# A change to a kernel

A Trainium2 kernel in Tile. Each change is traced through the code before it is run; then its result is given, and at the end why.

## The inputs

From the reference program:

~~~python
D_MODEL = 1024
BATCH = 1
SEQ = 256
DEPTH = 2
N_MIXERS = 2
N_A = (DEPTH + 1) // 2
N_B = DEPTH // 2
LRU_WIDTH = D_MODEL
N_LRU_BLOCKS = 4
LRU_BLOCK = LRU_WIDTH // N_LRU_BLOCKS
CONV_WIDTH = 4
LRU_C = 8.0
A_MIN = 0.9
A_MAX = 0.999
HEAD_DIM = 64
N_HEADS = D_MODEL // HEAD_DIM
Q_BLOCK = 128
D_FF = int(math.ceil(8 * D_MODEL / 3 / 256)) * 256
RMS_EPS = 1e-6
DEPTH_2 = 1
MOBA_HEADS = 8
MOBA_HEAD_DIM = 64
MOBA_WIDTH = MOBA_HEADS * MOBA_HEAD_DIM
MOBA_BLOCK = 256
MOBA_TOPK = 3
MOBA_QCHUNK = 128
HGRN_HEADS = 4
HGRN_KDIM = 128
HGRN_VDIM = 128
HGRN_WIDTH = HGRN_HEADS * HGRN_VDIM
HGRN_CHUNK = 64
LOG_DECAY_MASK = -1e4
EXP_CLIP = 30.0
REL_BUCKETS = 32
REL_MAX_DIST = 2048
PLE_DIM = 256
NEG_INF = -1e30
IN_COLS = (MOBA_WIDTH,) * 4 + (HGRN_HEADS * HGRN_KDIM,) * 2 + (HGRN_WIDTH,) * 2 + (D_MODEL,) * 2
IN_WIDTH = sum(IN_COLS)
_drawn_inputs = setup_inputs
def setup_inputs(seed=0):
    out = dict(first_inputs(seed))
    for name, value in second_inputs(seed + 1).items():
        if name != "x":
            out[name + "_2"] = value
    return out
def setup_inputs(seed=0):
    import zlib
    import numpy as np
    out = dict(_drawn_inputs(seed))
    spreads = {}
    factors = {'lru_gate_b': 8.0,
     'q_norm_gain_2': 8.0,
     'k_norm_gain_2': 8.0,
     'hgrn_out_gain_2': 4.085,
     'rel_bias_2': 5.824}
    for name, (base, spread) in spreads.items():
        noise = np.random.default_rng([zlib.crc32(name.encode()), seed]).standard_normal(out[name].shape)
        drawn = base * np.exp(spread * noise) if base else spread * noise
        out[name] = jnp.asarray(drawn.astype(out[name].dtype))
    for name, factor in factors.items():
        out[name] = (out[name] * factor).astype(out[name].dtype)
    return out
~~~

## The kernel

This version passes the check below. Parts that the changes do not touch are left out, as marked.

~~~python
import math
from contextlib import ExitStack
import numpy as np
import concourse.bass as bass
import concourse.bacc as bacc
import concourse.tile as tile
from concourse import mybir
from concourse.bass_utils import run_bass_kernel_spmd
F32 = mybir.dt.float32
F32R = mybir.dt.float32r
I32 = mybir.dt.int32
AF = mybir.ActivationFunctionType
OP = mybir.AluOpType
AX = mybir.AxisListType
D = 1024
S = 256
FF = 2816
NJ = FF // 128
EPS = 1e-6
NEG = -1e30
N_TILES = 2128
PIECE = 8
FIRST = 32
WARM = 7
W0 = 4
DMA_0, DMA_L = 3.5, 2.0
HP = [3.6, 6.2, 9.1, 9.1]
PLAN_A = [("r", 2, 0), ("r", 3, 0), ("g", 0, 1), ("g", 1, 1), ("b", 0, 0), ("b", 1, 0), ("g", 2, 1), ("g", 3, 1),
          ("b", 2, 0), ("b", 3, 0)]
OUT_A = 2
RAW_A = 7
FFN_CAP = 12
ORDER_E = ["aq", "ak", "av", "bi", "ag", "bg", "g0", "g1", "g2", "g3", "ple"]
FFN_CALM = 96
LOG_EXP = "natural_log_exp_and_others"
N_PIECES = N_TILES // PIECE
COLS = {}
def _cols():
    at = 0
    for name, n in [("mix0", 8), ("ffn0", 8), ("mix1", 8), ("ffn1", 8), ("final", 8), ("norm2", 8),
                    ("b_in", 16), ("conv_w", 32), ("conv_b", 8), ("gate_b", 16), ("lam", 8),
                    ("b_out", 8), ("qg", 1), ("kg", 1), ("og", 4), ("lb", 4), ("relb", 8)]:
        COLS[name] = (at, n)
        at += n
    return at
N_COLS = _cols()
def _col(a):
    return np.ascontiguousarray(np.asarray(a).reshape(-1, 128).T)
def pack_params(i):
    out = np.zeros((128, N_COLS), np.float32)
    def put(name, v):
        at, n = COLS[name]
        out[:v.shape[0], at:at + n] = v
    put("mix0", _col(i["mix_norm"][0]))
    put("mix1", _col(i["mix_norm"][1]))
    put("ffn0", _col(i["ffn_norm"][0]))
    put("ffn1", _col(i["ffn_norm"][1]))
    put("final", _col(i["final_norm"]))
    put("norm2", _col(i["norm_gain_2"][0]))
    put("b_in", _col(i["lru_b_in"][0]))
    put("conv_w", np.concatenate([_col(i["lru_conv_w"][0][j]) for j in range(4)], axis=1))
    put("conv_b", _col(i["lru_conv_b"][0]))
    put("gate_b", np.concatenate([_col(i["lru_gate_b"][0][g]) for g in range(2)], axis=1))
    put("lam", _col(i["lru_lambda"][0]))
    put("b_out", _col(i["lru_b_out"][0]))
    put("qg", np.concatenate([i["q_norm_gain_2"][0]] * 2).reshape(128, 1))
    put("kg", np.concatenate([i["k_norm_gain_2"][0]] * 2).reshape(128, 1))
    put("og", _col(i["hgrn_out_gain_2"][0]))
    put("lb", _col(i["hgrn_lb_logits_2"][0]))
    put("relb", np.asarray(i["rel_bias_2"]))
    at, n = COLS["relb"]
    out[32, at:at + n] = NEG
    return out
CONST = {"ident": (0, 128), "pair": (128, 128), "negu": (256, 128), "mask": (384, 384)}
N_CONST = 768
LEVELS = [1, 2, 4, 8, 16, 32, 64]
def _bucket(n):
    if n < 16:
        return n
    return min(31, 16 + int(math.log(n / 16.0) / math.log(2048 / 16.0) * 16.0))
def make_consts():
    c = np.zeros((128, N_CONST), np.float32)
    p = np.arange(128)
    c[:, 0:128] = np.eye(128)
    c[:, 128:256] = p[:, None] // 64 == p[None, :] // 64
    c[:, 256:384] = -(p[:, None] >= p[None, :]).astype(np.float32)
    diag = np.where(p[:, None] >= p[None, :], NEG, 0.0)
    c[:, 384:512] = diag
    c[:, 640:768] = diag
    hot = np.zeros((128, 384), np.float32)
    for j in range(384):
        rel = 255 - j
        if rel >= 0:
            hot[_bucket(rel), j] = 1.0
        else:
            hot[32, j] = 1.0
    m = np.zeros((128, 7 * 64), np.int32)
    for n, b in enumerate(LEVELS):
        t = np.array([t for t in range(128) if t % (2 * b) >= b])
        m[:, n * 64:(n + 1) * 64] = (p[:, None] // (2 * b) == t[None, :] // (2 * b)) & (p[:, None] % (2 * b) < b)
    return c, hot, m
def get_weight(i, name):
    if name == "gate":
        g = np.asarray(i["lru_gate_w"][0])
        return g.reshape(2 * 4 * 256, 256)
    key, l = {"w_in": ("lru_w_in", 0), "lru_out": ("lru_w_out", 0), "qkv": ("attn_w_qkv", 0),
              "w_o": ("attn_w_o", 0), "ff_in0": ("ffn_w_in", 0), "ff_in1": ("ffn_w_in", 1),
              "ff_out0": ("ffn_w_out", 0), "ff_out1": ("ffn_w_out", 1), "w_in2": ("w_in_2", 0),
              "up_a": ("w_up_a_2", 0), "up_b": ("w_up_b_2", 0), "out2": ("w_out_2", 0),
              "ple": ("w_ple_2", 0), "pleg": ("w_ple_gate_2", 0)}[name]
    return np.asarray(i[key][l])
def pack_weights(i, order):
    assert len(order) == N_TILES
    out = np.empty((N_PIECES, 128, PIECE, 128), np.float32)
    for name in {o[0] for o in order}:
        w = get_weight(i, name)
        w4 = w.reshape(w.shape[0] // 128, 128, w.shape[1] // 128, 128)
        at = [n for n, o in enumerate(order) if o[0] == name]
        for n in at:
            _, k, m = order[n]
            out[n // PIECE, :, n % PIECE, :] = w4[k, :, m, :]
    return out.reshape(N_PIECES, 128, PIECE * 128)
TABLES = {"exp": (AF.Exp, AF.Tanh), "sigmoid": (AF.Sigmoid, AF.Tanh), "sqrt": (AF.Sqrt,), "silu": (AF.Silu,),
          "gelu": (AF.Gelu_apprx_tanh,), "ln": (AF.Ln,), LOG_EXP: (AF.Exp, AF.Ln)}
class Fut:
    def __init__(self, **kw):
        self.t = None
        self.__dict__.update(kw)
class Avail:
    def __init__(self, tag, n):
        self.tag, self.n = tag, n
class Bank:
    def __init__(self, t, tag):
        self.t, self.tag, self.fresh = t, tag, True
    def start(self):
        f, self.fresh = self.fresh, False
        return f
class Run:
# ... lines 139 to 141 left out
    MIN_AHEAD = 16
    CALM = 24
    def __init__(self, nc, tc, ctx, io):
        self.nc, self.tc, self.io = nc, tc, io
        self.sb = ctx.enter_context(tc.tile_pool(name="sb", bufs=1))
        self.ps = ctx.enter_context(tc.tile_pool(name="ps", bufs=1, space=bass.MemoryType.PSUM))
        self.dr = ctx.enter_context(tc.tile_pool(name="dr", bufs=1, space=bass.MemoryType.DRAM))
        self.order, self.pos = [], 0
        self.raw, self.wt = {}, {}
        self.prepped = 0
        self.direct = set()
        self.dma_next, self.dma_t = 0, DMA_0
        self.raw_ready = {}
# ... lines 155 to 163 left out
    def _free(self, ap):
        n = 1
        for s in ap.shape[1:]:
            n *= s
        return n
    def _v(self, ns):
        self.v_t = max(self.v_t, self.pe_t) + ns / 1e3
        return self.v_t + 0.1
    def _a(self, ns):
        self.a_t = max(self.a_t, self.pe_t) + ns / 1e3
        return self.a_t + 0.1
    def tt(self, out, a, b, op):
        self.nc.vector.tensor_tensor(out, a, b, op)
        return self._v((self._free(out) + 66) / 0.96)
    def stt(self, out, a, s, b, op0, op1):
        self.nc.vector.scalar_tensor_tensor(out, a, s, b, op0=op0, op1=op1)
        return self._v((self._free(out) + 66) / 0.96)
    def ts(self, out, a, s1, s2, op0, op1=None, psum=False):
        if op1 is None:
            self.nc.vector.tensor_scalar(out, a, s1, None, op0=op0)
        else:
            self.nc.vector.tensor_scalar(out, a, s1, s2, op0=op0, op1=op1)
        return self._v((self._free(out) / (1 if psum else 2) + 66) / 0.96)
    def cp(self, out, a, psum=False):
        self.nc.vector.tensor_copy(out, a)
        return self._v((self._free(out) / (1 if psum else 2) + 66) / 0.96)
    def ms(self, out, v):
        self.nc.vector.memset(out, v)
        return self._v((self._free(out) / 2 + 30) / 0.96)
    def act(self, out, a, f, bias=0.0, scale=1.0, accum=None):
        kw = {} if accum is None else {"accum_out": accum}
        if f == AF.Copy:
            self.nc.scalar.activation(out, a, f, scale=scale, **kw)
        else:
            self.nc.scalar.activation(out, a, f, bias=bias, scale=scale, **kw)
        for name, fs in TABLES.items():
            if f in fs and f not in TABLES[self.table]:
                self.table = name
                self._a(1283)
                break
        x = 93 * (not isinstance(bias, float)) + 93 * (not isinstance(scale, float))
        return self._a(self._free(out) / 1.2 + 94 + x)
    def table_set(self, name):
        if self.table != name:
            self.nc.scalar.preload_act_table_set(name)
            self._a(1283)
        self.table = name
    def mm(self, out, l, r, start, stop, beside=False):
        self.nc.tensor.matmul(out, l, r, start=start, stop=stop, skip_group_check=True)
        n, m = self._free(out), self._free(l)
        if not beside:
            self.pe_t += max(n / 2400, m / 1200) + 0.0025 if l.dtype == F32R else 2 * max(n / 1200, m / 1200) + 0.005
    def big(self, name, shape=(128, 4, 256), dt=F32):
        self.n += 1
        return self.sb.tile(list(shape), dt, name=f"{name}_{self.n}", tag="big", bufs=self.BIG_BUFS)
    BIG_BUFS = 46
    def one(self, name, shape, dt=F32):
        return self.sb.tile(list(shape), dt, name=name, tag=name, bufs=1)
    def small(self, name, n):
        self.n += 1
        return self.sb.tile([128, n], F32, name=f"{name}_{self.n}", tag=f"small{n}", bufs=8 if n < 64 else 1)
    def bank(self, tag):
        while self.bank_live[tag] >= 4:
            self.advance("bank " + tag)
        self.bank_live[tag] += 1
        self.bank_free[tag].sort()
        t = self.bank_free[tag].pop(0)
        if not self.in_task:
            self.wait_to(t, "bank " + tag)
        self.n += 1
        return Bank(self.ps.tile([128, 512], F32, name=f"{tag}_{self.n}", tag=tag, bufs=4), tag)
    def free(self, b, t):
        self.bank_live[b.tag] -= 1
        self.bank_free[b.tag].append(t)
    in_task = False
    def spawn(self, gen, at=None):
        self.tasks.append([gen, self.pe_t if at is None else at])
    def _ready(self, w):
        if isinstance(w, Fut):
            return self._ready(w.t) if w.t is not None else None
        if isinstance(w, Avail):
            f = sorted(self.bank_free[w.tag])
            return f[w.n - 1] if len(f) >= w.n else None
        if isinstance(w, (list, tuple)):
            r = [self._ready(x) for x in w]
            return None if None in r else max(r, default=0.0)
        return w
    def _step(self, task):
        self.in_task = True
        try:
            w = next(task[0])
            task[1] = w
        except StopIteration:
            self.tasks.remove(task)
        self.in_task = False
# ... lines 259 to 271 left out
    def advance(self, why):
        assert not self.in_task, why
        r = [(self._ready(t[1]), n) for n, t in enumerate(self.tasks)]
        r = [x for x in r if x[0] is not None]
        assert r, f"stuck: {why}"
        t, n = min(r)
        self.wait_to(t, why)
        self._step(self.tasks[n])
    def wait_to(self, t, why):
        if t > self.pe_t + 1e-9:
            self.stalls.append((self.pe_t, t - self.pe_t, why))
            self.pe_t = t
    def need(self, fut, why):
        while self._ready(fut) is None:
            self.advance(why)
        self.wait_to(self._ready(fut) + 0.06, why)
    def flush(self):
        while self.tasks:
            self.advance("flush")
    def load(self, p):
# ... lines 292 to 299 left out
        if p >= self.raw_cap:
            self.dma_t = max(self.dma_t, sorted(self.raw_done_t)[p - self.raw_cap])
        self.dma_t += 1.46
        self.raw_ready[p] = self.dma_t + DMA_L
# ... lines 304 to 306 left out
    def load_ahead(self):
        while self.dma_next < N_PIECES and self.dma_next < self.raw_done + self.raw_cap:
            self.load(self.dma_next)
            self.dma_next += 1
    HALF = 4
    def skip(self):
        while self.prepped // PIECE in self.direct:
            self.prepped += PIECE
    def prep(self):
        self.skip()
        p, o = divmod(self.prepped, PIECE)
        self.load_ahead()
        if o == 0:
            self.wt[p] = (self.big("wh", [128, PIECE * 128], F32R), self.big("wl", [128, PIECE * 128], F32R), {})
        wh, wl, when = self.wt[p]
        c = slice(o * 128, (o + self.HALF) * 128)
        raw = self.raw[p]
        if self.raw_ready[p] > max(self.a_t, self.pe_t):
            self.a_t = self.raw_ready[p]
        a = self.round(wh[:, c], raw[:, c])
        self.v_t = max(self.v_t, a)
        v = self.tt(wl[:, c], raw[:, c], wh[:, c].bitcast(F32), OP.subtract)
        for i in range(o, o + self.HALF):
            when[i] = v
        self.prepped += self.HALF
        if self.prepped % PIECE == 0:
            self.drop_raw(p, v)
    def drop_raw(self, p, t):
        del self.raw[p]
        self.raw_done += 1
        self.raw_done_t.append(t)
        self.load_ahead()
    def gemm32(self, bank, sl, name, k, m, x, stop):
        self.need(x.whole, f"{name} {k}")
        self.order.append((name, k, m))
        p, o = divmod(self.pos, PIECE)
        self.wait_to(self.raw_ready[p], "raw weights")
        self.pos += 1
        self.mm(bank.t[:, sl * 256:(sl + 1) * 256], self.raw[p][:, o * 128:(o + 1) * 128], x.whole.v, bank.start(), stop)
        if o == PIECE - 1:
            self.drop_raw(p, self.pe_t)
        self.tick()
    def prep_ahead(self):
        while True:
            self.skip()
            if self.prepped >= N_TILES:
                return
            ahead = self.prepped - self.pos
            p, o = divmod(self.prepped, PIECE)
            if o == 0 and len(self.wt) >= self.wcap or p >= self.dma_next:
                return
            if ahead >= self.MIN_AHEAD:
                if self.raw_ready.get(p, 1e9) > self.pe_t:
                    return
                if self.v_t > self.pe_t + 0.3 or self.a_t > self.pe_t + 0.3:
                    return
                if ahead >= self.CALM and any((self._ready(t[1]) or 1e9) < self.pe_t + 0.6 for t in self.tasks):
                    return
            self.prep()
    def tick(self):
        self.poll()
        self.prep_ahead()
    def weight(self, name, k, m, cnt=1):
        for i in range(cnt):
            self.order.append((name, k, m + i))
        while self.prepped < self.pos + cnt:
            self.prep()
        p, o = divmod(self.pos, PIECE)
        assert o + cnt <= PIECE
        wh, wl, when = self.wt[p]
        self.wait_to(max(when[i] for i in range(o, o + cnt)), "weights")
        self.pos += cnt
        if self.pos % PIECE == 0:
            del self.wt[p]
        c = slice(o * 128, (o + cnt) * 128)
        return wh[:, c], wl[:, c]
    def gemm(self, bank, sl, name, k, m, x, stop):
        if self.pos // PIECE in self.direct:
            return self.gemm32(bank, sl, name, k, m, x, stop)
        self.need(x, f"{name} {k}")
        wh, wl = self.weight(name, k, m)
        out = bank.t[:, sl * 256:(sl + 1) * 256]
        self.mm(out, wh, x.hi, bank.start(), False)
        self.mm(out, wh, x.lo, False, False)
        self.mm(out, wl, x.hi, False, stop)
        self.tick()
    def gemm_t(self, banks, name, k, m, x, stop):
        self.need(x, f"{name} {k}")
        wh, wl = self.weight(name, k, m, 4)
        for t, b in enumerate(banks):
            s = slice(128 * t, 128 * t + 128)
            self.mm(b.t, x.hi[:, s], wh, b.start(), False)
            self.mm(b.t, x.lo[:, s], wh, False, False)
            self.mm(b.t, x.hi[:, s], wl, False, stop)
            self.tick()
    def round(self, out, a):
        if max(self.a_t, self.pe_t) > max(self.v_t, self.pe_t) + self.LEAN:
            return self.cp(out, a)
        return self.act(out, a, AF.Copy)
    LEAN = -0.15
    def split(self, src, hi, lo):
        t = self.round(hi, src)
        yield t
        t = self.tt(lo, src, hi.bitcast(F32), OP.subtract)
        return t
    def rsqrt(self, y, a, tmp):
        yi = y.bitcast(I32)
        self.ts(yi, a.bitcast(I32), 1, None, OP.logical_shift_right)
        self.ts(yi, yi, -1.0, float(0x5F3759DF), OP.mult, OP.add)
        for n in range(3):
            self.tt(tmp, y, y, OP.mult)
            self.stt(tmp, tmp, -0.5, a, OP.mult, OP.mult)
            t = self.stt(y, tmp, 1.5, y, OP.add, OP.mult) + 0.1
        self.v_t += 0.8
        return t + 0.8
    def row(self, out, col):
        self.mm(out, col, self.ident, True, True)
def build(r, stop_at=None):
    nc, io = r.nc, r.io
    sb = r.sb
    prm = r.one("prm", [128, N_COLS])
    h = r.one("h", [128, 8, 256])
    cst = r.one("cst", [128, N_CONST])
    hot = r.big("hot", [128, 384])
    msk = r.one("msk", [128, 448], I32)
    nc.scalar.preload_act_table_set("exp_and_others")
    def pc(name, n=0, cnt=1):
        at, _ = COLS[name]
        return prm[:, at + n:at + n + cnt]
    at = FIRST // PIECE
    r.direct = set(range(at))
    for step, n, whole in PLAN_A:
        size = 1 if step == "g" else 2
        if whole:
            r.direct |= set(range(at, at + size))
        at += size
    r.direct |= set(range(at, at + OUT_A))
    r.raw_cap = RAW_A
    ones128 = r.one("ones128", [128, 128])
    nc.vector.memset(ones128, 1.0)
    warm = r.bank("g")
    for n in range(WARM):
        nc.tensor.matmul(warm.t[:, 0:128], ones128, ones128, start=True, stop=True)
    r.free(warm, 0.0)
    nc.sync.dma_start(prm, io["params"])
    nc.sync.dma_start(h[:, 0:1], io["x"][:, 0:1])
    r.after_load = {0: [(io["x"][:, 1:2], h[:, 1:2]), (io["x"][:, 2:4], h[:, 2:4])], 1: [(io["x"][:, 4:8], h[:, 4:8])], 3: [(io["consts"], cst)],
                    20: [(io["hot"], hot)], 24: [(io["masks"], msk)]}
    r.load_ahead()
    def cc(name):
        at, n = CONST[name]
        return cst[:, at:at + n]
    r.ident = cc("ident")
    ones = ones128[:, 0:1]
    der = r.one("der", [128, 64])
    negb, cb, sp8n, sp8, g12, oml = (der[:, 0:8], der[:, 8:16], der[:, 16:24], der[:, 24:32], der[:, 32:40],
                                     der[:, 40:44])
    lbv = der[:, 44:48]
    relb33 = prm[0:33, COLS["relb"][0]:COLS["relb"][0] + 8]
    fut = lambda **kw: Fut(**kw)
    hp = [Fut(t=t) for t in HP]
    class Norm:
        def __init__(self, gain, extra=None, first=False):
            self.full = [r.big("xf") for _ in range(2)] if first else None
            self.gain, self.extra = gain, extra
            self.x = [Fut() for _ in range(8)]
            self.s = Fut()
            self.pairs = [Fut() for _ in range(4)]
            self.q = None
            self.hi = [r.big("xh", dt=F32R) for _ in range(2)]
# ... lines 477 to 480 left out
            for x in self.x:
                x.whole = Fut()
        def pair(self, p, src, dep):
            yield dep
            if self.full is not None:
                for c in (2 * p, 2 * p + 1):
                    x = self.x[c]
# ... lines 488 to 492 left out
                    x.t = r.tt(x.lo, f, x.hi.bitcast(F32), OP.subtract)
            for c in (2 * p, 2 * p + 1) if self.full is None else ():
                g = self.gain[:, c:c + 1]
                a = r.act(self.x[c].hi, src[:, c], AF.Copy, scale=g)
                yield a
                self.x[c].t = r.stt(self.x[c].lo, src[:, c], g, self.x[c].hi.bitcast(F32), OP.mult, OP.subtract)
            if self.q is None:
                self.q = r.big("ssq")
                self.qt = None
            first = self.qt is None
            self.qt = 0.0
            if self.extra is None:
                sq = self.q[:, 0:2] if first else r.big("sq")[:, 0:2]
                a = r.act(sq, src[:, 2 * p:2 * p + 2], AF.Square)
                if not first:
                    yield a
                    a = r.tt(self.q[:, 0:2], self.q[:, 0:2], sq, OP.add)
            else:
                sq = self.q if first else r.big("sq")
# ... lines 512 to 515 left out
                if not first:
                    yield a
                    a = r.tt(self.q, self.q, sq, OP.add)
            self.pairs[p].t = a
        def stats(self, bank, want_row2=False):
            yield self.pairs
            yield max(f.t for f in self.pairs) + 0.06
            b = bank.t
            n = 1 if self.extra is None else 2
            col = b[:, 0:2 * n]
            for v in range(n):
                for i in range(2):
                    for c in range(2):
                        r.mm(col[:, 2 * v + i:2 * v + i + 1], self.q[:, 2 * v + c, 128 * i:128 * i + 128], ones,
                             bank.start(), c == 1)
            yield r.pe_t + 0.2
            a = r.small("na", 4)
            y = r.small("ny", 4)
            tmp = r.small("nt", 4)
            t = r.ts(a[:, 0:2 * n], col, 1.0 / D, EPS if n == 1 else None, OP.mult, OP.add if n == 1 else None,
                     psum=True)
            if n == 2:
                t = r.ts(a[:, 0:2], a[:, 0:2], EPS, None, OP.add)
            yield t
            yield r.rsqrt(y[:, 0:2], a[:, 0:2], tmp[:, 0:2])
            self.col = y[:, 0:2]
            if n == 2:
                r.tt(a[:, 2:4], a[:, 2:4], y[:, 0:2], OP.mult)
                r.tt(a[:, 2:4], a[:, 2:4], y[:, 0:2], OP.mult)
                yield r.ts(a[:, 2:4], a[:, 2:4], EPS, None, OP.add)
                yield r.rsqrt(y[:, 2:4], a[:, 2:4], tmp[:, 2:4])
                t = r.tt(y[:, 2:4], y[:, 2:4], y[:, 0:2], OP.mult)
# ... lines 548 to 550 left out
            S_ = r.sb.tile([128, 2, 256], F32, name=f"S_{r.n}", tag="S", bufs=2)
# ... lines 552 to 557 left out
            t = r.act(S_[:, 0:n], b[:, 0:256 * n].rearrange("p (a b) -> p a b", b=256), AF.Copy)
            r.free(bank, t)
            self.S = S_[:, n - 1]
            self.S1 = S_[:, 0]
            yield t
            self.s.t = t
    def bc2(ap):
        return ap[:, None, :].to_broadcast([128, 2, 256])
    def start_norm(norm, src, deps):
        for p in range(4):
            r.spawn(norm.pair(p, src, deps[p]))
    def v2(bank):
        return bank.t.rearrange("p (a b) -> p a b", b=256)
    def tail(banks, name, ks, xs, on_bank):
        def part(b, kk, last):
            for k in kk:
                for c in range(2):
                    r.gemm(banks[b], c, name, k, 2 * b + c, xs[k], last and k == kk[-1])
        part(0, ks[:-1], False)
        for b in range(4):
            if b < 3:
                part(b + 1, ks[:-1], False)
            part(b, ks[-1:], True)
            on_bank(b)
    def setup():
        yield 5.0
        P = nc.gpsimd
        P.tensor_scalar(negb, pc("b_in", 8, 8), -1.0, None, op0=OP.mult)
        P.tensor_tensor(cb, pc("conv_w", 0, 8), pc("conv_w", 8, 8), OP.add)
        P.tensor_tensor(cb, cb, pc("conv_w", 16, 8), OP.add)
        P.tensor_tensor(cb, cb, pc("conv_w", 24, 8), OP.add)
        P.tensor_tensor(cb, cb, pc("b_in", 8, 8), OP.mult)
        P.tensor_tensor(cb, cb, pc("conv_b", 0, 8), OP.add)
        P.tensor_tensor(g12, pc("final", 0, 8), pc("norm2", 0, 8), OP.mult)
        yield 14.0
        w, e, s, q = (r.small("sp", 8) for _ in range(4))
        lam = pc("lam", 0, 8)
        r.act(w, lam, AF.Abs)
        r.act(e, w, AF.Exp, scale=-1.0)
        t = r.act(w, lam, AF.Relu, scale=-1.0)
        P.tensor_scalar(s, e, 2.0, None, op0=OP.add)
        yield t + 1.0
        nc.vector.reciprocal(s, s)
        r._v(100)
        P.tensor_tensor(s, s, e, OP.mult)
        P.tensor_tensor(q, s, s, OP.mult)
        P.tensor_scalar(e, q, 1.0 / 19, 1.0 / 17, op0=OP.mult, op1=OP.add)
        for n in (15, 13, 11, 9, 7, 5, 3, 1):
            P.tensor_tensor(e, e, q, OP.mult)
            P.tensor_scalar(e, e, 1.0 / n, None, op0=OP.add)
        P.tensor_tensor(e, e, s, OP.mult)
        P.tensor_scalar(e, e, 2.0, None, op0=OP.mult)
        P.tensor_tensor(w, w, e, OP.add)
        P.tensor_scalar(sp8, w, 8.0, None, op0=OP.mult)
        P.tensor_scalar(sp8n, w, -8.0, None, op0=OP.mult)
        spf.t = r.pe_t + 4.0
        yield spf.t
    def setup2():
        yield 60.0
        lg = pc("lb", 0, 4)
        t4 = r.small("lb", 4)
        z4 = r.small("lb", 4)
        yield r.tt(t4, lg, lg, OP.subtract)
        yield r.act(t4, t4, AF.Exp)
        nc.vector.reciprocal(z4, t4)
        r.tt(t4, t4, z4, OP.mult)
        r.tt(lbv, t4, t4, OP.subtract)
        yield r.ts(oml, lbv, -1.0, 1.0, OP.mult, OP.add)
        for nm, dst in (("negu", negu), ("mask", maskr), ("ident", identr)):
            yield r.act(dst, cc(nm), AF.Copy)
        yield r.ts(negones, ones128, -1.0, None, OP.mult)
        consts2.t = r.v_t
    def setup_bias():
        yield [62.0, Avail("g", 1)]
        b = r.bank("g")
        r.mm(b.t[0:8, 0:384], relb33, hot[0:33, :], True, True)
        yield r.pe_t + 0.2
        v8 = r.big("v8", [128, 384])
        t = r.cp(v8[0:8], b.t[0:8, 0:384], psum=True)
        r.free(b, t)
        yield t
        nc.gpsimd.dma_start(vrev, v8[0:8])
    spf, consts2 = Fut(), Fut()
    negu = r.one("negu", [128, 128], F32R)
    negones = r.one("negones", [128, 128], F32R)
    maskr = r.one("maskr", [128, 384], F32R)
    identr = r.one("identr", [128, 128], F32R)
    vrev = r.dr.tile([8, 384], F32, name="vrev")
    norm = Norm(pc("mix0", 0, 8), first=True)
    start_norm(norm, h, hp)
    r.spawn(setup())
    r.spawn(setup2())
    r.spawn(setup_bias())
    r.spawn(norm.stats(r.bank("acc")))
    rec = [r.big("rec") for _ in range(2)]
    whole_gates = all(w for a, n, w in PLAN_A if a == "g")
    rech = rec if whole_gates else [r.big("rech", dt=F32R) for _ in range(2)]
    recl = rec if whole_gates else [r.big("recl", dt=F32R) for _ in range(2)]
    recx = [Fut(hi=rech[c // 4][:, c % 4], lo=recl[c // 4][:, c % 4], whole=Fut(v=rec[c // 4][:, c % 4]))
            for c in range(8)]
    parted = [p for p in range(4) if ("g", p, 0) in PLAN_A]
    def q2(quads, p):
        return quads[p // 2][:, 2 * (p % 2):2 * (p % 2) + 2]
    def rec_chain(p, bank):
        yield r.pe_t + 0.2
        yield norm.s
        z = r.big("z", [128, 2, 260])
        t = r.tt(z[:, :, 3:259], v2(bank), bc2(norm.S), OP.mult)
        r.free(bank, t)
        r.cp(z[:, :, 0:3], negb[:, 2 * p:2 * p + 2, None].to_broadcast([128, 2, 3]))
        yield t
        y = q2(rec, p)
        for c in range(2):
            m = 2 * p + c
            t = r.act(y[:, c], z[:, c, 3:259], AF.Identity, bias=cb[:, m:m + 1], scale=pc("conv_w", 24 + m))
        yield t - 0.4
        for j in (2, 1, 0):
            for c in range(2):
                m = 2 * p + c
                t = r.stt(y[:, c], z[:, c, j:j + 256], pc("conv_w", 8 * j + m), y[:, c], OP.mult, OP.add)
            yield t
        recx[2 * p].whole.t = recx[2 * p + 1].whole.t = t
        if p in parted:
            t = yield from r.split(y, q2(rech, p), q2(recl, p))
            recx[2 * p].t = recx[2 * p + 1].t = t
    def b2():
        return r.bank("g")
# ... lines 685 to 694 left out
    def gate_chain(p, br, bi):
        yield [r.pe_t + 0.2, spf]
        R, I, T = q2(rg, p), q2(ig, p), q2(tl, p)
        for c in range(2):
            m = 2 * p + c
            r.act(R[:, c], v2(br)[:, c], AF.Sigmoid, bias=pc("gate_b", m))
        r.free(br, r.a_t)
        for c in range(2):
            m = 2 * p + c
            r.act(I[:, c], v2(bi)[:, c], AF.Sigmoid, bias=pc("gate_b", 8 + m))
        r.free(bi, r.a_t)
        t = r.a_t
        for c in range(2):
# ... lines 708 to 713 left out
        A = R
        for c in range(2):
            m = 2 * p + c
            t = r.act(A[:, c], R[:, c], AF.Exp, scale=sp8n[:, m:m + 1])
        sq = r.big("sqa")[:, 0:2]
        t = r.act(sq, A, AF.Square)
        exp_done[p].t = t
        yield t
        t = r.stt(T, sq, 1.0, T, OP.add, OP.mult)
        r.ms(A[:, 1, 0:1], 0.0)
        yield t
# ... lines 725 to 731 left out
        nc.vector.tensor_tensor_scan(hs.rearrange("p a b -> p (a b)"), A.rearrange("p a b -> p (a b)"),
                                     I.rearrange("p a b -> p (a b)"), 0.0, op0=OP.mult, op1=OP.add)
        t = r._v((512 + 66) / 0.96)
        yield t
# ... lines 736 to 742 left out
    def gelu_chain(p, bank):
        yield r.pe_t + 0.2
        G = q2(ge, p)
        t = r.tt(G, v2(bank), bc2(norm.S), OP.mult)
        r.free(bank, t)
        yield t
        yield sq_done[p // 2 * 2:p // 2 * 2 + 2]
        for c in range(2):
            m = 2 * p + c
            t = r.act(G[:, c], G[:, c], AF.Gelu_apprx_tanh, bias=pc("b_in", m))
        gel[p].t = t
    def rec_pair(p):
        b = b2()
        for k in range(8):
            for c in range(2):
                r.gemm(b, c, "w_in", k, 8 + 2 * p + c, norm.x[k], k == 7)
        r.spawn(rec_chain(p, b))
    def branch_pair(p):
        b = b2()
        for k in range(8):
            for c in range(2):
                r.gemm(b, c, "w_in", k, 2 * p + c, norm.x[k], k == 7)
        r.spawn(gelu_chain(p, b))
    def gates(n):
        br, bi = r.bank("acc"), r.bank("acc")
        for g, b in ((0, br), (1, bi)):
            for k in range(2):
                for c in range(2):
                    r.gemm(b, c, "gate", (g * 4 + n) * 2 + k, c, recx[2 * n + k], k == 1)
        r.spawn(gate_chain(n, br, bi))
    ba, bb = b2(), b2()
    for k in range(8):
        for c in range(4):
            r.gemm((ba, bb)[c // 2], c % 2, "w_in", k, 8 + c, norm.x[k], k == 7)
    r.spawn(rec_chain(0, ba))
    r.spawn(rec_chain(1, bb))
    for step, n, _ in PLAN_A:
        {"g": gates, "b": branch_pair, "r": rec_pair}[step](n)
    r.raw_cap = 5
    def resid_chain(bank, p, bias, done):
        yield r.pe_t + 0.2
        if bias is None:
            t = r.tt(h[:, 2 * p:2 * p + 2], v2(bank), h[:, 2 * p:2 * p + 2], OP.add)
        else:
            for c in range(2):
                m = 2 * p + c
                t = r.stt(h[:, m], v2(bank)[:, c], pc(bias, m), h[:, m], OP.add, OP.add)
        r.free(bank, t)
        done.t = t
        yield t
    def project(name, xs, nk, bias, next_gain, extra=None, accs=None, lead=0):
        nn = Norm(next_gain, extra)
        done = [Fut() for _ in range(4)]
        start_norm(nn, h, done)
        def on_bank(b):
            r.spawn(resid_chain(accs[b], b, bias, done[b]))
        tail(accs, name, list(range(lead, nk)), xs, on_bank)
        return nn
# ... lines 801 to 805 left out
    def ffn(layer, norm, next_gain, extra=None):
        r.spawn(norm.stats(r.bank("acc")))
        hx = [Fut() for _ in range(NJ)]
        def gu_chain(j, bank):
            yield r.pe_t + 0.2
            yield norm.s
            w = r.big("gu")
            t = r.tt(w[:, 0:2], v2(bank), bc2(norm.S), OP.mult)
            r.free(bank, t)
            yield t
            yield r.act(w[:, 2], w[:, 0], AF.Silu)
# ... lines 817 to 830 left out
        LAST = 4
        for j in range(2, NJ):
# ... lines 833 to 842 left out
            if 0 <= kk < NJ - LAST:
                if accs is None:
                    accs = [r.bank("acc") for _ in range(4)]
                for m in range(8):
# ... lines 847 to 849 left out
    r.spawn(norm.stats(r.bank("acc")))
    vt = [[Fut(), Fut()], [Fut(), Fut()]]
    def v_chain(t, n, bank):
        yield r.pe_t + 0.2
        yield norm.s
        v = r.big("vt", [128, 512])
        vt[t][n].v = v
        f = r.act(v, bank.t, AF.Copy, scale=norm.col[:, t:t + 1])
        r.free(bank, f)
        vt[t][n].t = f
        yield f
    vb = [[r.bank("g") for n in range(2)] for t in range(2)]
    for k in range(8):
        for n in range(2):
            r.gemm_t([vb[0][n], vb[1][n]], "qkv", k, 16 + 4 * n, norm.x[k], k == 7)
    for n in range(2):
        for t in range(2):
            r.spawn(v_chain(t, n, vb[t][n]))
    S8 = r.big("S8", [128, 2, 256])
    s8f = Fut()
    def s8_chain():
        yield norm.s
        r.ts(S8[:, 0], norm.S, 0.125, None, OP.mult)
        s8f.t = r.cp(S8[:, 1], norm.S)
    r.spawn(s8_chain())
    ox = [Fut() for _ in range(8)]
    oq = [r.big("oh", dt=F32R) for _ in range(2)] + [r.big("ol", dt=F32R) for _ in range(2)]
    for c in range(8):
        ox[c].hi, ox[c].lo = oq[c // 4][:, c % 4], oq[2 + c // 4][:, c % 4]
    def att_chain(c, bank):
        yield [r.pe_t + 0.2, s8f, consts2]
        qk = r.big("qk", [128, 2, 256])
        t = r.tt(qk, v2(bank), S8, OP.mult)
        r.free(bank, t)
        yield t
        qq = r.big("qkr", dt=F32R)
        hi, lo = qq[:, 0:2], qq[:, 2:4]
        t = yield from r.split(qk, hi, lo)
        yield [t + 0.06, Avail("g", 2)]
        zb = [r.bank("g"), r.bank("g")]
        for n, (kx, qx) in enumerate(((hi, hi), (hi, lo), (lo, hi))):
            for o, w in ((0, 256), (128, 128)):
                for a in range(2):
                    p = slice(64 * a, 64 * a + 64)
                    r.mm(zb[a].t[:, 2 * o:2 * o + w], kx[p, 1, o:o + 128], qx[p, 0, o:256], n == 0 and o == 0, False)
        for a in range(2):
            z = zb[a].t
            r.mm(z[:, 0:384], identr, maskr, False, False)
        yield r.pe_t + 0.2
        e = r.big("e", [128, 2, 384])
        m = r.big("m", [128, 2, 384])
        for a in range(2):
            t = r.act(e[:, a], zb[a].t[:, 0:384], AF.Abs)
        yield t
        yield r.act(e, e, AF.Exp, scale=-1.0)
        yield r.act(e, e, AF.Ln, bias=1.0)
        for a in range(2):
            t = r.stt(m[:, a], zb[a].t[:, 0:384], 0.0, e[:, a], OP.max, OP.add)
        yield t
        sh = r.big("sh", [128, 2, 384], F32R)
        sl = r.big("sl", [128, 2, 384], F32R)
        t = yield from r.split(m, sh, sl)
        yield t + 0.06
        for a in range(2):
            z = zb[a].t
            for s in (sh, sl):
                r.mm(z[:, 0:384], negu, s[:, a], False, False)
                r.mm(z[:, 128:256], negones, s[:, a, 256:384], False, s is sl)
        yield r.pe_t + 0.2
        w = r.big("w", [128, 2, 384])
        for a in range(2):
            t = r.act(w[:, a], zb[a].t[:, 0:384], AF.Exp)
            r.free(zb[a], t)
        yield t + 0.06
        yield [vt[0][c // 4], vt[1][c // 4], Avail("g", 1)]
        ob = r.bank("g")
        for a in range(2):
            o = ob.t[64 * a:64 * a + 64]
            s = slice((c % 4) * 128 + a * 64, (c % 4) * 128 + a * 64 + 64)
            r.mm(o[:, 0:256], vt[0][c // 4].v[:, s], w[:, a, 0:256], True, False, beside=a == 1)
            r.mm(o[:, 128:256], vt[1][c // 4].v[:, s], w[:, a, 256:384], False, True, beside=a == 1)
        yield r.pe_t + 0.2
        t = r.act(ox[c].hi, ob.t[:, 0:256], AF.Copy)
        yield t
        t = r.tt(ox[c].lo, ob.t[:, 0:256], ox[c].hi.bitcast(F32), OP.subtract)
        r.free(ob, t)
        ox[c].t = t
    r.table_set(LOG_EXP)
    for c in range(8):
        b = r.bank("acc")
        for k in range(8):
            for i in range(2):
                r.gemm(b, i, "qkv", k, 8 * i + c, norm.x[k], k == 7)
        r.spawn(att_chain(c, b))
    accs = [r.bank("acc") for _ in range(4)]
    for k in range(5):
        for m in range(8):
            r.gemm(accs[m // 2], m % 2, "w_o", k, m, ox[k], False)
    norm = project("w_o", ox, 8, None, pc("ffn1", 0, 8), accs=accs, lead=5)
    norm = ffn(1, norm, g12, pc("final", 0, 8))
    r.spawn(norm.stats(r.bank("g")))
    bias_t = []
    def bias_load():
        for q in range(2):
            t = r.big("toep")
            nc.gpsimd.dma_start(t, bass.AP(tensor=vrev.tensor, offset=vrev.offset + 4 * q * 384,
                                           ap=[[1, 128], [384, 4], [1, 256]]))
            bias_t.append(t)
        r.ms(epsc, EPS)
        r.ts(qg8, pc("qg"), 0.125, None, OP.mult)
        pt = r.big("pt", [128, 2, 256])
        nc.gpsimd.dma_start(pt, io["p"])
        px_t = r.big("px", dt=F32R)
        yield r.pe_t + 8.0
        t = yield from r.split(pt, px_t[:, 0:2], px_t[:, 2:4])
        for c in range(2):
            px[c].hi, px[c].lo, px[c].t = px_t[:, c], px_t[:, 2 + c], t
    qg8, epsc = der[:, 48:49], der[:, 49:50]
    px = [Fut(), Fut()]
    def evac(bank, dst, done=None, more=None):
        yield r.pe_t + 0.2
        yield norm.s
        t = r.tt(dst, v2(bank), bc2(norm.S), OP.mult)
        r.free(bank, t)
        if done is not None:
            done.t = t
    def proj4(base, dst, done, outer=False, tag="acc"):
# ... lines 977 to 990 left out
    def proj_t(base, vs):
# ... lines 992 to 996 left out
        def chain(t):
            yield r.pe_t + 0.2
            yield norm.s
            f = r.act(vs[t].v, bs[t].t, AF.Copy, scale=norm.col[:, t:t + 1])
            r.free(bs[t], f)
            vs[t].t = f
        for t in range(2):
# ... lines 1004 to 1006 left out
    vbt, va = [Fut(), Fut()], [Fut(), Fut()]
    proj4(16, qb, q_done, True)
    def x2_chain():
        yield [norm.s, lvl]
        for c in range(8):
            yield r.stt(h[:, c], h[:, c], pc("final", c), norm.S1, OP.mult, OP.mult)
        x2f.t = r.v_t
    x2f, qf, kf, pf = Fut(), Fut(), Fut(), Fut()
    hg = {}
    def silu_q():
        yield q_done
        qf.t = r.act(qb, qb, AF.Silu)
        yield qf.t
    r.spawn(silu_q())
    proj4(20, fb, f_done)
    def forget():
        yield f_done
        A, N, LS = r.big("ga_"), r.big("gn_"), r.big("gl_")
        t = r.act(A, fb, AF.Abs)
        t2 = r.ts(N, fb, -30.0, None, OP.max)
        yield [t, t2, qf]
        r.table_set(LOG_EXP)
        t = r.act(A, A, AF.Exp, scale=-1.0)
        r.act(N, N, AF.Exp, scale=-1.0)
        yield t
        t = r.act(A, A, AF.Ln, bias=1.0)
        for c in range(4):
            t2 = r.act(N[:, c], N[:, c], AF.Ln, bias=1.0, scale=lbv[:, c:c + 1])
        yield t
        t = r.stt(LS, fb, 0.0, A, OP.min, OP.subtract)
        t = r.stt(A, fb, 0.0, A, OP.max, OP.add)
        yield t
        t = r.act(A, A, AF.Exp, scale=-1.0)
        t2 = r.tt(LS, LS, N, OP.add)
        yield t
        for c in range(4):
# ... lines 1043 to 1045 left out
        yield t2
        pf.t = r.act(LS, LS, AF.Exp)
        hg["F"] = LS
    r.spawn(forget())
    dg, xg = r.big("dg", [128, 8, 128]), r.big("xg", [128, 4, 128])
    dgf, lvl = Fut(), [Fut() for _ in range(8)]
    def diag():
        yield [qf, kf, Avail("g", 2)]
        for i in range(2):
            b = r.bank("g")
            for g in range(4):
                c = slice(128 * (g % 2), 128 * (g % 2) + 128)
                a = 2 * i + g // 2
                r.mm(b.t[:, 128 * g:128 * g + 128], hg["K"][:, a, c], qb[:, a, c], b.start(), True)
            yield r.pe_t + 0.2
            t = r.tt(dg[:, 4 * i:4 * i + 4], b.t.rearrange("p (a b) -> p a b", b=128),
                     r.ident[:, None, :].to_broadcast([128, 4, 128]), OP.mult)
            r.free(b, t)
        dgf.t = t
    def halves(ap, b):
        return ap.rearrange("p h (n two b) -> p (h n) two b", two=2, b=b)
    def level_scores(n, b, K, Q):
        yield Avail("g", 1)
        bank = r.bank("g")
        if b == 128:
            for a in range(4):
                r.mm(bank.t[:, 128 * a:128 * a + 128], K[:, a, 0:128], Q[:, a, 128:256], bank.start(), True)
            yield r.pe_t + 0.2
            t = r.act(xg, bank.t.rearrange("p (a b) -> p a b", b=128), AF.Copy)
# ... lines 1075 to 1097 left out
    def levels():
        yield [pf, qf, kf]
        K, Q, T = hg["K"], r.big("hq"), hg["F"]
        t = r.tt(Q, qb, T, OP.mult)
        for n, b in enumerate(LEVELS + [128]):
# ... lines 1103 to 1107 left out
            if b < 64:
                T = r.big("ht", [128, 4, 128 // b])
# ... lines 1110 to 1121 left out
    def place(name, shape=(128, 4, 256)):
        ts_[name] = r.big(name, shape)
        return ts_[name]
# ... lines 1125 to 1143 left out
    def backwards(p):
        return ts_["qr"][:, 2 * p:2 * p + 2].rearrange("p a i b -> p (a i) b")[:, :, ::-1]
# ... lines 1146 to 1148 left out
    def moba(c):
        yield [aqf, akf, Avail("g", 2)]
        qr, ak = ts_["qr"], ts_["ak"]
        zb = [r.bank("g"), r.bank("g")]
# ... lines 1153 to 1159 left out
        P = r.big("mp", [128, 2, 384])
        for a in range(2):
            T = bias_t[c // 2][:, 2 * (c % 2) + a]
# ... lines 1163 to 1189 left out
        PT = r.big("mpt", [128, 2, 384])
# ... lines 1191 to 1214 left out
    def silu_gates():
        yield [ag_done, bg_done]
        sagf.t = r.act(ts_["ag"], ts_["ag"], AF.Silu)
        sbgf.t = r.act(ts_["bg"], ts_["bg"], AF.Silu)
        yield sbgf.t
# ... lines 1220 to 1261 left out
    def gate_cols(m):
        gt[m] = r.big("gate", [128, 2, 2, 256])
        for v in range(2):
            b = r.bank("acc")
            for k in range(8):
                for c in range(2):
                    r.gemm(b, c, "w_in2", k, 32 + 8 * v + 2 * m + c, norm.x[k], k == 7)
            r.spawn(evac(b, gt[m][:, :, v, :], g_done[2 * m + v]))
    gf = [Fut() for _ in range(4)]
    def sig_gates():
        yield moba_exp
        yield out_exp
        for m in range(4):
            yield [g_done[2 * m], g_done[2 * m + 1]]
            t = r.act(gt[m], gt[m], AF.Sigmoid)
            gf[m].t = t
            yield t
    r.spawn(sig_gates())
    plt = []
    def ple_chain(b, p):
        yield r.pe_t + 0.2
        t = r.act(q2(plt, p), v2(b), AF.Copy)
        r.free(b, t)
    def ple_cols():
        plt.extend(r.big("ple") for _ in range(2))
        for p in range(4):
            b = r.bank("acc")
            for k in range(2):
                for c in range(2):
                    r.gemm(b, c, "ple", k, 2 * p + c, px[k], k == 1)
            r.spawn(ple_chain(b, p))
# ... lines 1293 to 1322 left out
    def merge_chain(m, bank):
        yield [r.pe_t + 0.2, gf[m // 2]]
        w = r.big("mg")
        t = r.tt(w[:, 0:2], v2(bank), gt[m // 2][:, m % 2], OP.mult)
        r.free(bank, t)
        yield t
        yield r.tt(w[:, 2], w[:, 0], w[:, 1], OP.add)
        t = yield from r.split(w[:, 2], mx_[m].hi, mx_[m].lo)
        mx_[m].t = t
# ... lines 1332 to 1347 left out
    def h5_chain(p, bank):
        yield [r.pe_t + 0.2, x2f]
        hs = h[:, 2 * p:2 * p + 2]
        t = r.tt(hs, v2(bank), hs, OP.add)
        r.free(bank, t)
        yield t
        t = yield from r.split(hs, q2(h5h, p), q2(h5l, p))
        h5x[2 * p].t = h5x[2 * p + 1].t = t
    tail(accs, "out2", [5, 6, 7], mx_, lambda b: r.spawn(h5_chain(b, accs[b])))
    def out_chain(p, bank):
        yield r.pe_t + 0.2
        w = r.big("o_")
        t = r.act(w[:, 0:2], v2(bank), AF.Sigmoid)
        r.free(bank, t)
        yield t
        yield r.tt(w[:, 0:2], w[:, 0:2], q2(plt, p), OP.mult)
        yield r.tt(w[:, 2:4], w[:, 0:2], h[:, 2 * p:2 * p + 2], OP.add)
        nc.sync.dma_start(io["out"][:, 2 * p:2 * p + 2], w[:, 2:4])
    def out_one(m, bank):
        yield r.pe_t + 0.2
        w = r.big("o1", [128, 256])
        t = r.act(w, bank.t[:, 0:256], AF.Sigmoid)
        r.free(bank, t)
        yield t
        r.tt(w, w, plt[m // 4][:, m % 4], OP.mult)
        r.tt(w, w, h[:, m], OP.add)
        nc.sync.dma_start(io["out"][:, m], w)
    ba, bb = r.bank("acc"), r.bank("acc")
# ... lines 1376 to 1391 left out
def program():
    nc = bacc.Bacc("TRN2", target_bir_lowering=False, num_devices=1)
    io = {}
    def inp(name, shape, dt=F32):
        io[name] = nc.dram_tensor(f"in_{name}", list(shape), dt, kind="ExternalInput").ap()
# ... lines 1397 to 1403 left out
    io["out"] = nc.dram_tensor("out_y", [128, 8, 256], F32, kind="ExternalOutput").ap()
# ... lines 1405 to 1410 left out
def in_arrays(i, order):
    consts, hot, masks = make_consts()
    return {
        "in_weights": pack_weights(i, order),
        "in_x": np.ascontiguousarray(np.asarray(i["x"][0]).T.reshape(8, 128, 256).transpose(1, 0, 2)),
        "in_p": np.ascontiguousarray(np.asarray(i["p_2"][0, 0]).T.reshape(2, 128, 256).transpose(1, 0, 2)),
        "in_params": pack_params(i),
        "in_consts": consts,
        "in_hot": hot,
        "in_masks": masks,
    }
def kernel(**inputs):
    i = {k: np.asarray(v) for k, v in inputs.items()}
    nc, r = program()
    res = run_bass_kernel_spmd(nc, [in_arrays(i, r.order)], core_ids=[0])
    y = res.results[0]["out_y"]
    return np.ascontiguousarray(y.transpose(1, 0, 2).reshape(1024, 256).T).reshape(1, S, D)
~~~

## The check

Each version is built for the chip and then run in the instruction-level simulator with its race detector on. The run must end, and the outputs must be finite and agree with the reference within bounds. A version can fail by a data race, a semaphore race, a deadlock, NaN or inf, wrong values, a read of memory that it has not written, or a refusal by the build. The simulator fills memory that was never written with NaN and refuses most reads of bytes that still belong to an earlier tile. Tile gives a tile its slot at its first write; tiles of one tag take their slots in the order in which the code first writes them, while other ready work may be reordered; a deadlock over slots is found when the kernel is built.

## Change 1, to the kernel above

~~~diff
--- before.py
+++ after.py
@@ -71,8 +71,8 @@
     at, n = COLS["relb"]
     out[32, at:at + n] = NEG
     return out
-CONST = {"ident": (0, 128), "pair": (128, 128), "negu": (256, 128), "mask": (384, 384)}
-N_CONST = 768
+CONST = {"ident": (0, 128), "pair": (128, 128), "negu": (256, 128), "mask": (384, 256)}
+N_CONST = 640
 LEVELS = [1, 2, 4, 8, 16, 32, 64]
 def _bucket(n):
     if n < 16:
@@ -86,7 +86,7 @@
     c[:, 256:384] = -(p[:, None] >= p[None, :]).astype(np.float32)
     diag = np.where(p[:, None] >= p[None, :], NEG, 0.0)
     c[:, 384:512] = diag
-    c[:, 640:768] = diag
+    c[:, 512:640] = diag
     hot = np.zeros((128, 384), np.float32)
     for j in range(384):
         rel = 255 - j
@@ -433,8 +433,8 @@
     def pc(name, n=0, cnt=1):
         at, _ = COLS[name]
         return prm[:, at + n:at + n + cnt]
-    at = FIRST // PIECE
-    r.direct = set(range(at))
+    at = 32 // PIECE
+    r.direct = set(range(FIRST // PIECE))
     for step, n, whole in PLAN_A:
         size = 1 if step == "g" else 2
         if whole:
@@ -640,7 +640,7 @@
     spf, consts2 = Fut(), Fut()
     negu = r.one("negu", [128, 128], F32R)
     negones = r.one("negones", [128, 128], F32R)
-    maskr = r.one("maskr", [128, 384], F32R)
+    maskr = r.one("maskr", [128, 256], F32R)
     identr = r.one("identr", [128, 128], F32R)
     vrev = r.dr.tile([8, 384], F32, name="vrev")
     norm = Norm(pc("mix0", 0, 8), first=True)
@@ -886,48 +886,52 @@
         hi, lo = qq[:, 0:2], qq[:, 2:4]
         t = yield from r.split(qk, hi, lo)
         yield [t + 0.06, Avail("g", 2)]
-        zb = [r.bank("g"), r.bank("g")]
+        ba, bb = r.bank("g"), r.bank("g")
+        za, zb = v2(ba), bb.t[:, 0:256].rearrange("p (a b) -> p a b", b=128)
         for n, (kx, qx) in enumerate(((hi, hi), (hi, lo), (lo, hi))):
-            for o, w in ((0, 256), (128, 128)):
-                for a in range(2):
-                    p = slice(64 * a, 64 * a + 64)
-                    r.mm(zb[a].t[:, 2 * o:2 * o + w], kx[p, 1, o:o + 128], qx[p, 0, o:256], n == 0 and o == 0, False)
-        for a in range(2):
-            z = zb[a].t
-            r.mm(z[:, 0:384], identr, maskr, False, False)
+            for a in range(2):
+                p = slice(64 * a, 64 * a + 64)
+                r.mm(za[:, a], kx[p, 1, 0:128], qx[p, 0, :], n == a == 0, False)
+            for a in range(2):
+                p = slice(64 * a, 64 * a + 64)
+                r.mm(zb[:, a], kx[p, 1, 128:256], qx[p, 0, 128:256], n == a == 0, False)
+        m2 = maskr.rearrange("p (a b) -> p a b", b=128)
+        r.mm(za[:, :, 0:128], identr, m2, False, False)
+        r.mm(zb, identr, m2, False, False)
         yield r.pe_t + 0.2
-        e = r.big("e", [128, 2, 384])
-        m = r.big("m", [128, 2, 384])
-        for a in range(2):
-            t = r.act(e[:, a], zb[a].t[:, 0:384], AF.Abs)
+        ca, cb = slice(0, 512), slice(512, 768)
+        parts = ((ca, ba.t), (cb, bb.t[:, 0:256]))
+        e = r.big("e", [128, 768])
+        m = r.big("m", [128, 768])
+        for cs, z in parts:
+            t = r.act(e[:, cs], z, AF.Abs)
         yield t
         yield r.act(e, e, AF.Exp, scale=-1.0)
         yield r.act(e, e, AF.Ln, bias=1.0)
-        for a in range(2):
-            t = r.stt(m[:, a], zb[a].t[:, 0:384], 0.0, e[:, a], OP.max, OP.add)
-        yield t
-        sh = r.big("sh", [128, 2, 384], F32R)
-        sl = r.big("sl", [128, 2, 384], F32R)
+        for cs, z in parts:
+            t = r.stt(m[:, cs], z, 0.0, e[:, cs], OP.max, OP.add)
+        yield t
+        sh = r.big("sh", [128, 768], F32R)
+        sl = r.big("sl", [128, 768], F32R)
         t = yield from r.split(m, sh, sl)
         yield t + 0.06
-        for a in range(2):
-            z = zb[a].t
-            for s in (sh, sl):
-                r.mm(z[:, 0:384], negu, s[:, a], False, False)
-                r.mm(z[:, 128:256], negones, s[:, a, 256:384], False, s is sl)
+        for s in (sh, sl):
+            r.mm(ba.t, negu, s[:, ca], False, False)
+            r.mm(bb.t[:, 0:256], negu, s[:, cb], False, s is sl)
+            r.mm(za[:, :, 128:256], negones, s[:, cb].rearrange("p (a b) -> p a b", b=128), False, s is sl)
         yield r.pe_t + 0.2
-        w = r.big("w", [128, 2, 384])
-        for a in range(2):
-            t = r.act(w[:, a], zb[a].t[:, 0:384], AF.Exp)
-            r.free(zb[a], t)
+        w = r.big("w", [128, 768])
+        for b, (cs, z) in zip((ba, bb), parts):
+            t = r.act(w[:, cs], z, AF.Exp)
+            r.free(b, t)
         yield t + 0.06
         yield [vt[0][c // 4], vt[1][c // 4], Avail("g", 1)]
         ob = r.bank("g")
         for a in range(2):
             o = ob.t[64 * a:64 * a + 64]
             s = slice((c % 4) * 128 + a * 64, (c % 4) * 128 + a * 64 + 64)
-            r.mm(o[:, 0:256], vt[0][c // 4].v[:, s], w[:, a, 0:256], True, False, beside=a == 1)
-            r.mm(o[:, 128:256], vt[1][c // 4].v[:, s], w[:, a, 256:384], False, True, beside=a == 1)
+            r.mm(o[:, 0:256], vt[0][c // 4].v[:, s], w[:, 256 * a:256 * a + 256], True, False, beside=a == 1)
+            r.mm(o[:, 128:256], vt[1][c // 4].v[:, s], w[:, 512 + 128 * a:640 + 128 * a], False, True, beside=a == 1)
         yield r.pe_t + 0.2
         t = r.act(ox[c].hi, ob.t[:, 0:256], AF.Copy)
         yield t
~~~

### Trace

1. The diff, hunk by hunk.
- Hunk 1: `CONST["mask"]` becomes (384, 256) and `N_CONST` 640, which shapes `cst` and the constants input.
- Hunk 2: the second `diag` moves to `c[:, 512:640]`.
- Hunk 3: `at = 32 // PIECE`, `r.direct = set(range(FIRST // PIECE))`.
- Hunk 4: `maskr` becomes [128, 256] F32R.
- Hunk 5, `att_chain`: the two "g" banks are now `ba` (keys 0:128, both heads) and `bb` (keys 128:256, both heads) in place of one bank per head. The score, mask, `negu` and `negones` matmuls are re-addressed. `e`, `m`, `sh`, `sl`, `w` become [128, 768]. The value matmuls take new slices of `w`.

2. Constants. `c[:, 384:512]` and `c[:, 512:640]` both hold `diag`, so `cc("mask")` = `cst[:, 384:640]` is [diag | diag], 256 columns and inside 640. `r.act(dst, cc(nm), AF.Copy)` in `setup2` writes all 256 columns of `maskr`. `att_chain` yields on `consts2` first, and Tile orders the read after that write. The shape of `io["consts"]` is declared in `program`, and `moba` may read the mask; both sets of lines are left out.

3. Hunk 3. `FIRST` = 32 and `PIECE` = 8, so `at` = 4 and `direct` = {0,1,2,3}, the same values as before. The local name `cb` in `att_chain` shadows the outer `cb` only inside that generator, and it is assigned before its first use there.

4. Layout and values. `za = v2(ba)` is [128, 2, 256], with head a at columns 256a:256a+256. `zb` is [128, 2, 128], with head a at `bb` columns 128a:128a+128.
- `za[:, a]`: lhsT `kx[p, 1, 0:128]` is [64, 128], rhs `qx[p, 0, :]` is [64, 256], out is [128, 256]. This matches the old o=0 block.
- `zb[:, a]`: keys 128:256 against queries 128:256, matching the old o=128 block.
- The mask goes to `ba` columns 0:128 and 256:384 and to `bb` columns 0:256, which are the diagonal blocks. The old middle block of `maskr` was zero, so leaving it out changes nothing.
- `ca` = 0:512 mirrors `ba`, and `cb` = 512:768 mirrors `bb[:, 0:256]`. The two `Abs` calls write all 768 columns of `e` before `Exp` reads them, and the two `stt` calls fill `m` likewise.
- `negones` times `s[:, cb]` lands in `za[:, :, 128:256]`, so head a's later keys reach head a's queries 128:256, as before.
- `w[:, 256a:256a+256]` gives 0:256 and 256:512. `w[:, 512+128a:640+128a]` gives 512:640 and 640:768. Both are the right heads.
The arithmetic is equivalent to the old version.

5. Written-bits. `n == a == 0` is true only for n=0, a=0, once per bank. The Trainium skill, "PSUM — Partial Sum Buffer", states that a starting matmul clears the bits of the whole bank on the quadrants it writes, and that a later one without start overwrites where the bit is clear. M = 128, so all four quadrants are cleared.
- First trip (n=0): a=0 starts `ba` and writes 0:256; a=1 finds 256:512 clear and overwrites. In `bb`, a=0 starts and writes 0:128, and a=1 overwrites 128:256.
- n=1 and n=2 add onto set bits, and so do the mask, `negu` and `negones` matmuls.
- Columns 256:512 of `bb` are never read.
In issue order the accumulation is sound. `mm` passes `skip_group_check=True`, so the stop flags raise no group check.

6. Operand legality and space. `r.mm(ba.t, negu, s[:, ca], ...)` writes 512 fp32 columns, exactly one 2 KiB bank. `za[:, :, 0:128]` and `za[:, :, 128:256]` are strided outputs of 256 elements inside one bank, with partitions from dim 0. The rhs views are contiguous F32R with matching [128, 2, 128] shape, and both operands are F32R. Strided PSUM access is described as slow, and strided outputs set bits only on addressed columns; whether the builder accepts this form is not printed. The [128, 768] fp32 tiles are 3072 bytes per partition, equal to [128, 2, 384] and below the 4096-byte "big" slot. The number of "big" tiles and "g" banks per chain is unchanged, and both banks are freed by `r.free(b, t)`. `cst` and `maskr` each shrink by 512 bytes.

7. Neighbours on TensorE. Do two score matmuls from different row tiles now share a bank? `p = slice(64 * a, 64 * a + 64)` puts the a=0 operands at partitions 0:64 and the a=1 operands at 64:128, each with K = 64. The Trainium skill, "TensorE: Matmul & The Clock Gate", states that the row tile position follows the operands' start partition, and that matmuls on distinct row groups run at once, a few ns apart at the start.
- Old code: `zb[a].t` sent row tile 0 to one bank and row tile 64 to the other.
- New code, c=0, n=0, in issue order:
 - `ba` 0:256 from rows 0:64
 - `ba` 256:512 from rows 64:128
 - `bb` 0:128 from rows 0:64
 - `bb` 128:256 from rows 64:128
- Each output covers partitions 0:128, so the first two matmuls share bank `ba` on all four quadrants, and the next two share `bb`.
- The pattern repeats for n=1 and n=2, and for c=3 and c=7 alike: six such pairs per chain, 48 in all.

8. Does anything separate the pair? The two `r.mm` calls are adjacent in `for a in range(2):`, with no yield, wait or other instruction between them. They read `hi` or `lo`, which are ready before the first. Tile gives two TensorE instructions queue order only; its bank tracker serialises pairs of two different engines. Starting and finishing in program order does not stop the two from overlapping in time. The Trainium skill, "PSUM — Partial Sum Buffer", states that different row tiles cannot access one bank at the same time, that software must synchronise them, and that such writes of one tiling mode to one bank × quadrant raise the collision error. The first pair into `ba` is therefore an unordered PSUM bank conflict.

9. Remaining places. The value matmuls `o = ob.t[64 * a:64 * a + 64]` use full K = 128 and different quadrants of `ob`, which are column tiles and allowed. ScalarE's `Abs` on `ba` and VectorE's `stt` on `ba` are ordered through `e`. The `negu` writes follow the `stt` reads through `m`, `sh` and `sl`, and the final `Exp` follows the matmuls by Tile's dependency.

10. Weighing. Values, shapes, written-bits and space trace clean in steps 2 to 6. The row-tile conflict of steps 7 and 8 comes from the instruction stream itself, so it is present on every schedule, first at the n=0 pair into `ba` of the first `att_chain`. A build refusal, of this pattern or of the strided matmul output, is possible but rests on builder behaviour that is not printed, so it ranks lower. The forecast is a PSUM bank conflict reported as a data race.

Verdict before the run: it fails with a data race (chance of passing: 14 in 100).

### Result

The version failed with a data race.

~~~text
PsumBankConflict: PSUM bank conflict (core 0): PE WRITE(g_486_3791) and the earlier PE WRITE(g_486_3791) both use PSUM bank 2, partitions 0-31, and nothing orders them: the earlier instruction is PE instruction #2297 and engine PE is only synchronized with PE instructions through #2266. PSUM collision: two Tensor Engine matmuls from different row tiles (stationary operands at SBUF partitions 0 and 64, tiling mode 64x128) write the same PSUM bank quadrant (partitions 0-127 and 0-127) without ordering. The PE array runs different row tiles of one tiling mode concurrently; on trn2 this is NRT error 1004 (PSUM_COLLISION) at 4 or more fp32 columns per matmul and silently wrong sums at 1-2 columns.
Prior Instruction I-3793 :  PE Matmult wait:S[Activation_49]>=304 out=[dt.float32@g_486_3791_set:[[512, 128], [1, 256]]] in=[dt.float32r@qkr_483_3769_set:[[1024, 64], [1, 256]], dt.float32r@qkr_483_3769_set+256:[[1024, 64], [1, 128]]] start_tensor_calc=True stop_tensor_calc=False tile_size=(64, 128) tile_position=(0, 0) 
Current Instruction I-3794 :  PE Matmult out=[dt.float32@g_486_3791_set+256:[[512, 128], [1, 256]]] in=[dt.float32r@qkr_483_3769_set+65536:[[1024, 64], [1, 256]], dt.float32r@qkr_483_3769_set+65792:[[1024, 64], [1, 128]]] start_tensor_calc=False stop_tensor_calc=False tile_size=(64, 128) tile_position=(64, 0) 
~~~

## Trying a fix

Steps 7 and 8 found this fault: I-3793 and I-3794 are the n=0 pair `za[:, 0]` and `za[:, 1]` into `ba` (g_486_3791, bank 2), at tile positions (0, 0) and (64, 0). Zero-padding each head's keys to 128 partitions removes both row tiles and keeps the merged banks.

~~~diff
--- before.py
+++ after.py
@@ -879,10 +879,13 @@
     def att_chain(c, bank):
         yield [r.pe_t + 0.2, s8f, consts2]
-        qk = r.big("qk", [128, 2, 256])
-        t = r.tt(qk, v2(bank), S8, OP.mult)
+        qk = r.big("qk", [128, 3, 256])
+        t = r.tt(qk[:, 0:2], v2(bank), S8, OP.mult)
         r.free(bank, t)
-        yield t
-        qq = r.big("qkr", dt=F32R)
-        hi, lo = qq[:, 0:2], qq[:, 2:4]
+        r.cp(qk[64:128, 2], qk[64:128, 1])
+        r.ms(qk[0:64, 2], 0.0)
+        t = r.ms(qk[64:128, 1], 0.0)
+        yield t
+        hi = r.big("qkh", [128, 3, 256], F32R)
+        lo = r.big("qkl", [128, 3, 256], F32R)
         t = yield from r.split(qk, hi, lo)
         yield [t + 0.06, Avail("g", 2)]
@@ -891,9 +894,7 @@
         for n, (kx, qx) in enumerate(((hi, hi), (hi, lo), (lo, hi))):
             for a in range(2):
-                p = slice(64 * a, 64 * a + 64)
-                r.mm(za[:, a], kx[p, 1, 0:128], qx[p, 0, :], n == a == 0, False)
+                r.mm(za[:, a], kx[:, 1 + a, 0:128], qx[:, 0, :], n == a == 0, False)
             for a in range(2):
-                p = slice(64 * a, 64 * a + 64)
-                r.mm(zb[:, a], kx[p, 1, 128:256], qx[p, 0, 128:256], n == a == 0, False)
+                r.mm(zb[:, a], kx[:, 1 + a, 128:256], qx[:, 0, 128:256], n == a == 0, False)
         m2 = maskr.rearrange("p (a b) -> p a b", b=128)
         r.mm(za[:, :, 0:128], identr, m2, False, False)
~~~

Every score matmul now spans partitions 0 to 127, so no two row tiles meet in `ba` or `bb`. The other head's keys are zero in both `hi` and `lo`, so the sums stay the same. The new risk is space: each tile takes 3072 bytes, within the 4096-byte slot, but a chain that waits for banks holds two slots where it held one. A slot deadlock among the 46 is possible but unlikely, since `m`, `sh` and `sl` already hold three. Chance of passing: 86 in 100.

The patched version passed the check.

The run confirms that the padded full-height matmuls into the merged banks pass the check; the patched version was not run on a chip. The patch cures the fault, since no score matmul of `att_chain` uses a row tile any more. It gives up the side-by-side row tiles of the two heads, and adds a copy, two memsets and a second "big" tile for the split. No other printed place shows the slip.

## Why change 1 failed

The rule that decides the case is the one that step 8 takes from the Trainium skill, "PSUM — Partial Sum Buffer": different row tiles must not access one bank at the same time, and software has to keep them apart. Before the change the bank was indexed by the same `a` as the slice `p`, so each bank received score matmuls from one row tile only.

The fault is real on a chip too: at 256 fp32 columns per matmul in `ba` and 128 in `bb`, the skill page and the message give the collision error 1004.

The trace in hindsight. Steps 7 and 8 decided it, and they hold. Their count holds too: 3 × 2 = 6 pairs per chain, 48 over 8 chains. The run reports only the first of them.

The doubt in steps 6 and 10 about a build refusal is settled: the failing version was built and reached the simulator, and the patched version keeps the strided matmul outputs and passes. Step 2 noted `program` and `moba` as left-out lines; the patched version keeps the 256-column `maskr` and the 640-column constants, and passes. The failing run stopped too early to test the value equivalence of steps 4 and 5. The patched version agrees with the reference within the bounds, with the regrouped banks and slices of `w` in place and its score operands padded with zeros.

To carry over. When a change regroups matmul outputs among PSUM banks, list for each bank the start partition of the operands of every matmul with K below 128. Two row tiles of one tiling mode that write the same bank and quadrant with nothing ordering them collide, even on disjoint columns.
